# A change to a kernel

A Trainium2 kernel in Tile. Each change is traced through the code before it is run; then its result is given, and at the end why.

## The inputs

From the reference program:

~~~python
D_MODEL = 2048
BATCH = 1
SEQ = 256
DEPTH = 2
N_MIXERS = 2
N_MLSTM = (DEPTH + 1) // 2
N_GDN = DEPTH // 2
CHUNK = 64
EPS = 1e-6
ML_H = 4
ML_DV = D_MODEL // ML_H
ML_DQK = ML_DV // 2
GATE_SOFTCAP = 15.0
GK_H = 16
GV_H = 32
GD_K = 128
GD_V = 128
CONV_K = 4
MEM_LEN = 256
XA_H = 4
XA_DH = 128
D_FF = 4 * D_MODEL
ML_SPLITS = np.cumsum([ML_H * ML_DQK, ML_H * ML_DQK, ML_H * ML_DV, ML_H * ML_DV, ML_H]).tolist()
ML_IN = 2 * ML_H * ML_DQK + 2 * ML_H * ML_DV + 2 * ML_H
GDN_QKV = 2 * GK_H * GD_K + GV_H * GD_V
GDN_SPLITS = np.cumsum([GDN_QKV, GV_H * GD_V, GV_H]).tolist()
GDN_IN = GDN_QKV + GV_H * GD_V + 2 * GV_H
kernel_name = "hybrid_mlstm_gdn_memxattn_sandwich"
_drawn_inputs = setup_inputs
def setup_inputs(seed: int = 0) -> dict:
    key = jax.random.key(seed)
    ks = jax.random.split(key, 24)
    f32 = jnp.float32
    def nrm(k, shape, fan_in):
        return jax.random.normal(k, shape, f32) * (fan_in ** -0.5)
    def gain(k, shape):
        return 1.0 + 0.02 * jax.random.normal(k, shape, f32)
    dt = jnp.exp(jax.random.uniform(ks[20], (N_GDN, GV_H), f32) * (math.log(0.1) - math.log(0.001)) + math.log(0.001))
    return {
        "x": jax.random.normal(ks[0], (BATCH, SEQ, D_MODEL), f32),
        "mem": jax.random.normal(ks[1], (BATCH, MEM_LEN, D_MODEL), f32),
        "norm_g": gain(ks[2], (DEPTH, 6, D_MODEL)),
        "mem_norm_g": gain(ks[3], (D_MODEL,)),
        "w_mem_kv": nrm(ks[4], (D_MODEL, 2 * XA_H * XA_DH), D_MODEL),
        "w_xq": nrm(ks[5], (DEPTH, D_MODEL, XA_H * XA_DH), D_MODEL),
        "w_xo": nrm(ks[6], (DEPTH, XA_H * XA_DH, D_MODEL), XA_H * XA_DH),
        "w_up": nrm(ks[7], (DEPTH, D_MODEL, D_FF), D_MODEL),
        "w_down": nrm(ks[8], (DEPTH, D_FF, D_MODEL), D_FF),
        "mlstm_w_in": nrm(ks[9], (N_MLSTM, D_MODEL, ML_IN), D_MODEL),
        "mlstm_b_gates": jnp.concatenate([0.1 * jax.random.normal(ks[10], (N_MLSTM, ML_H), f32),
                                          3.0 + 3.0 * jax.random.uniform(ks[11], (N_MLSTM, ML_H), f32)], axis=-1),
        "mlstm_head_g": gain(ks[12], (N_MLSTM, ML_H * ML_DV)),
        "mlstm_w_out": nrm(ks[13], (N_MLSTM, ML_H * ML_DV, D_MODEL), ML_H * ML_DV),
        "gdn_w_in": nrm(ks[14], (N_GDN, D_MODEL, GDN_IN), D_MODEL),
        "gdn_conv_w": nrm(ks[15], (N_GDN, CONV_K, GDN_QKV), CONV_K),
        "gdn_a_log": jnp.log(jax.random.uniform(ks[16], (N_GDN, GV_H), f32, 1.0, 16.0)),
        "gdn_dt_bias": dt + jnp.log(-jnp.expm1(-dt)),
        "gdn_norm_g": gain(ks[17], (N_GDN, GD_V)),
        "gdn_w_out": nrm(ks[18], (N_GDN, GV_H * GD_V, D_MODEL), GV_H * GD_V),
    }
def setup_inputs(seed=0):
    import zlib
    import numpy as np
    out = dict(_drawn_inputs(seed))
    spreads = {}
    factors = {}
    for name, (base, spread) in spreads.items():
        noise = np.random.default_rng([zlib.crc32(name.encode()), seed]).standard_normal(out[name].shape)
        drawn = base * np.exp(spread * noise) if base else spread * noise
        out[name] = __import__('jax').numpy.asarray(drawn.astype(out[name].dtype))
    for name, factor in factors.items():
        out[name] = (out[name] * factor).astype(out[name].dtype)
    return out
~~~

## The kernel

This version passes the check below. Parts that the changes do not touch are left out, as marked.

~~~python
from contextlib import ExitStack
import concourse.bass as bass
from concourse import mybir
from concourse.masks import make_identity
from concourse._compat import with_exitstack
F32 = mybir.dt.float32
F32R = mybir.dt.float32r
AF = mybir.ActivationFunctionType
ALU = mybir.AluOpType
AX = mybir.AxisListType
PSUM = bass.MemoryType.PSUM
P = 128
T = 256
D = 2048
KB = D // P
UK = 4
UN = 512
# ... lines 18 to 20 left out
GV_H, GK_H = 32, 16
# ... lines 22 to 31 left out
class Weights:
# ... lines 33 to 38 left out
        self.first, self.n_pair, self.more, self.halves, self.last = 0, 0, None, 0, None
# ... lines 40 to 45 left out
    def add_pair(self, key, w, k0, n0, parts, whole):
        src = w[k0 : k0 + 2 * P, n0 : n0 + 2 * UN]
        self.plan += [(key, src, (part, whole)) for part in parts]
    def after(self, load):
        if self.last:
            self.tc.add_manual_dep(load.ins, self.last.ins.name, mybir.DependencyInfo(
                mybir.DependencyClass.NoSync, mybir.DependencyReason.DATA), reason="issue order")
        self.last = load
# ... lines 54 to 66 left out
        (rows_, raw), sums = self.rows, self.sums
# ... lines 68 to 98 left out
    def begin(self, place=None):
# ... lines 100 to 102 left out
        key, src, part = self.plan[self.done]
# ... lines 104 to 108 left out
        hi, lo, tiles, halves = [], [], [], []
# ... lines 110 to 120 left out
        for k0 in range(0, kb, hb):
# ... lines 122 to 128 left out
            def split(follow=None, k0=k0, raw=raw):
# ... lines 130 to 133 left out
                if kb == KB and n < P:
                    h_, l_ = ht[:, k0 : k0 + hb, 0:n], ht[:, k0 : k0 + hb, n : 2 * n]
# ... lines 136 to 145 left out
                h_, l_ = ht[:, k0 : k0 + hb, :n], lt[:, k0 : k0 + hb, :n]
# ... lines 147 to 165 left out
def trunk(ctx: ExitStack, tc, x, mem, norm_g, mem_norm_g, w_mem_kv, w_xq, w_xo, w_up, w_down,
# ... lines 167 to 169 left out
    V, S, G, PE = nc.vector, nc.scalar, nc.gpsimd, nc.tensor
# ... lines 171 to 173 left out
    acts = ctx.enter_context(tc.tile_pool(name="acts", bufs=1))
    tmp = ctx.enter_context(tc.tile_pool(name="tmp", bufs=2))
# ... lines 176 to 228 left out
        G.affine_select(out=m, in_=m, compare_op=op, fill=0.0, base=0, pattern=[[mult, P]], channel_multiplier=-mult)
# ... lines 230 to 233 left out
    def behind(ins, *others):
        for o in others:
            tc.add_manual_dep(ins.ins, o.ins.name, mybir.DependencyInfo(
                mybir.DependencyClass.NoSync, mybir.DependencyReason.DATA), reason="issue order")
# ... lines 238 to 250 left out
    def psum(name):
        return ps.tile([P, 512], F32, tag="ps", bufs=3, name=name)
    def acc(name):
        return ps.tile([P, 512], F32, tag="acc", bufs=5, name=name)
    def t256(name, bufs=4):
        return tmp.tile([P, T], F32, tag="t256", bufs=bufs, name=name)
# ... lines 257 to 275 left out
                junk = tmp.tile([P, 512], F32, tag="pair", bufs=3, name="junk")
# ... lines 277 to 287 left out
    def split_into(dst, src, scale=None):
# ... lines 289 to 302 left out
        for i, s_ in enumerate(parts):
# ... lines 304 to 310 left out
        S.activation(dst, src, AF.Sqrt, bias=bias, scale=scale)
        V.reciprocal(dst, dst)
    def spread(dst, col0, col1, other=None):
# ... lines 314 to 326 left out
    def prod_feat(key, srcs, n_fb, evac, wide=True, before=None, lead=None, apart=None, begun=None, slot=None):
        nk = len(srcs)
        by_token = lambda ap, t: ap.rearrange("p (h t x) -> p h t x", h=2, t=2)[:, :, t, :]
        for c0 in range(0, n_fb, 4):
            nf = min(4, n_fb - c0)
            accs, k, last_t = None, 0, first_m if begun else None
            if lead and c0 == 0:
                accs = [acc(f"{key}{f}") for f in range(nf)]
                units = [ws.take(key, 1) for _ in range(2)]
                for t in range(2):
                    for i, (hi, lo, kb, n) in enumerate(units):
                        for j in (0, 2, 1, 3):
                            s_ = srcs[i * UK + j]
# ... lines 340 to 348 left out
            while k < nk:
# ... lines 350 to 371 left out
                for f, j in order:
                    a, kk = accs[f], k + j
                    wh, wl = hi[j][:, f * P : f * P + fw], lo[j][:, f * P : f * P + fw]
                    if wide:
# ... lines 376 to 381 left out
                        m = PE.matmul(a[:fw, T:], wl, srcs[kk][:, 0:T], start=False, stop=(kk == nk - 1),
                                      skip_group_check=True)
# ... lines 384 to 393 left out
    def prod_tall(key, srcs, n_fb, evac, ahead=None, then=None, wide=False, slot=None):
        for f in range(n_fb):
            hi, lo, nk, n = ws.take(key, ahead)
            a = acc(f"{key}{f}")
            for k in range(nk):
                if wide:
                    PE.matmul(a, hi[k], srcs[k][:, :], start=(k == 0), stop=False, skip_group_check=True)
                    m = PE.matmul(a[:, T:], lo[k], srcs[k][:, 0:T], start=False, stop=(k == nk - 1),
                                  skip_group_check=True)
# ... lines 403 to 422 left out
        two = small.tile([2 * n, n], F32, tag="two" + key, bufs=1, name="two" + key)
# ... lines 424 to 430 left out
    def prod_tok(key, srcs, n_ch, evac, after=None, post=None, start=None, free=None, split=False, slot=None):
# ... lines 432 to 434 left out
        def fetch(i):
            c, k = steps[i]
            if k == 0:
                if start:
                    start(c)
                for t in range(2):
                    accs[c, t] = acc(f"{key}{c}_{t}")
            units[i] = ws.take(key, 2 if i == 0 and nk == UK else None)
# ... lines 443 to 461 left out
        for p_ in pairs:
            last = p_[-1] == len(steps) - 1
# ... lines 464 to 513 left out
    class Chunk:
        def __init__(self, c):
            self.c = c
        def __getitem__(self, at):
            p, t, s_ = at
# ... lines 519 to 552 left out
                self.made["row"] = spread_sb(self.tok, self.name + "_rb")
            return self.made["row"]
    class Post:
# ... lines 556 to 563 left out
        def load_gain(self, ch):
# ... lines 565 to 568 left out
            src = norm_g[self.l : self.l + 1, self.s, ch * 512 : (ch + 1) * 512]
# ... lines 570 to 593 left out
                    self.y3[t] = tmp.tile([P, 512], F32, tag="pair", bufs=3, name="y3")
# ... lines 595 to 620 left out
        def half(self, ch, t):
# ... lines 622 to 624 left out
            for i in (0, 2, 1, 3):
# ... lines 626 to 628 left out
                g_, d, s_ = gain(*self.nxt, kb), self.h[kb], banks[i // 2][:, i % 2 * P : (i % 2 + 1) * P]
# ... lines 630 to 690 left out
    ws.more = kv_stack.enter_context(tc.tile_pool(name="wmore", bufs=5))
# ... lines 692 to 700 left out
    first = []
# ... lines 702 to 729 left out
    last = []
# ... lines 731 to 761 left out
    prod_feat("k_m", mh, XA_H, lambda f, a: join(a, "km", dst=kmT[:, f, :]), begun=next_chunk)
# ... lines 763 to 775 left out
    def h_forms(h):
        j = len(forms)
        full = tmp.tile([P, 2, T], F32, tag="pair", bufs=3, name="full")
# ... lines 779 to 781 left out
        s_ = tmp.tile([P, 4, P], F32, tag="gain", name="ssum")
        if j < 4:
            hl = acts.tile([P, 2, 4, P], F32R, tag=f"y{j}", name=f"s{j}")
            h_, l_ = hl[:, 0], hl[:, 1]
        else:
            h_, l_ = (acts.tile([P, 4, P], F32R, tag=f"u{2 * j + i}", name=f"s{j}_{i}") for i in range(2))
        V.tensor_tensor(s_[:, 0], a21, a22, ALU.add)
        V.tensor_tensor(s_[:, 2], a11, a21, ALU.subtract)
        V.tensor_tensor(s_[:, 1], s_[:, 0], a11, ALU.subtract)
        V.tensor_tensor(s_[:, 3], a12, s_[:, 1], ALU.subtract)
        S.copy(h_, s_)
        V.tensor_tensor(l_, s_, h_, ALU.subtract)
        forms.append((h_, l_))
# ... lines 795 to 806 left out
    V.tensor_tensor(kmT, kmT, rm_b[:, None, :].to_broadcast([P, XA_H, T]), ALU.mult)
# ... lines 808 to 810 left out
    ws.more = None
    todo = [(2, 0), (2, 1), (3, 0), (3, 1)]
    def x_rest(c):
        if todo:
            k, t = todo.pop(0)
            xrms.add(xk[k][:, t, :], t, k)
    def mlstm(sc, h, rms, before):
        rs = Scales(rms.rstd, "ml")
        qk = [acts.tile([P, 2, T], F32, tag=f"u{f}", name=f"qk{f}") for f in range(8)]
        def ev_qk(f, s_, a):
            d, h_ = qk[f][:, s_, :], t256("h_qk")
            with tc.high_priority(offset=URGENT):
                S.copy(d, a[:, 0:T])
                S.copy(h_, a[:, T:])
            return nc.gpsimd.dma_start(d, h_, accum_op=ALU.add)
        vs = {}
        def keep_v(g, banks, part):
            if part == 0:
                vs.update((2 * g + i, sc.tile([P, 2, 512], F32, tag="v", bufs=4, name="v")) for i in range(2))
                vs["m"] = [tmp.tile([P, 512], F32, tag="pair", bufs=3, name=f"m{i}") for i in (1, 6, 7)]
            (c11, c21), (c12, c22) = ([vs[2 * g + i][:, t, :] for t in range(2)] for i in range(2))
            m1, m6, m7 = vs["m"]
            to = (m1, c11, c12, c22, m6, m7, c21)
            for i in ((0, 1, 2), (3, 4, 5, 6))[part]:
                vs["last"] = S.activation(to[i], banks[i], AF.Copy, scale=-1.0 if i == 6 else 1.0)
# ... lines 836 to 843 left out
        form = lambda i, j: tuple(s_[:, i, :] for s_ in forms[j])
# ... lines 845 to 853 left out
        p_ = raw_gates.pop()(end_q)
# ... lines 855 to 857 left out
        S.activation(th, gz, AF.Tanh, scale=1.0 / CAP)
# ... lines 859 to 867 left out
        for f in range(4, KB):
            hi, lo, nk, _ = ws.take("qk")
            a = psum("qk")
            for k in range(nk):
                PE.matmul(a, hi[k], h[k][:, :], start=(k == 0), stop=False, skip_group_check=True)
            for k in range(nk):
                PE.matmul(a[:, T:], lo[k], h[k][:, 0:T], start=False, stop=(k == nk - 1), skip_group_check=True)
            joined = ev_qk(f % 8, f // 8, a)
            for _ in range(1 if f < 11 else 2):
                if rest:
                    d, a = rest.pop(0)
                    behind(nc.gpsimd.dma_start(d, a, accum_op=ALU.add), joined)
            for g, j, part in v_after[f]:
                if (j, part) == (0, 0):
                    banks = [acc(f"m{i}") for i in range(5)] + [psum(f"m{i}") for i in range(5, 7)]
# ... lines 883 to 896 left out
        pm, rds, ls, dms, sums = {}, {}, {}, {}, {}
# ... lines 898 to 900 left out
        at = []
        def mm(*a, **kw):
            behind(PE.matmul(*a, **kw), at[0])
        def sums_of(hd):
            l0, l1 = ls[hd] = t256("l0"), sc.tile([P, P], F32, tag="l1", name="l1")
# ... lines 906 to 908 left out
        def decay(hd):
            (l0, l1), ep = ls.pop(hd), psum("ep")
            mm(ep[:, 0:P], tri_gt, l0[:, 0:P], start=True, stop=False, skip_group_check=True)
            mm(ep[:, P : 2 * P], tri_gt, l1, start=False, stop=False, skip_group_check=True)
            mm(ep[:, 2 * P : 3 * P], tri_gt, l0[:, P:], start=False, stop=False, skip_group_check=True)
            mm(ep[:, 2 * P : 3 * P], ones, l1, start=False, stop=True, skip_group_check=True)
# ... lines 915 to 919 left out
        def scores(hd):
            sp, dm = psum("sp"), dms.pop(hd)
            for blk, st, tt in ((0, 0, 0), (1, 1, 1), (2, 0, 1)):
                for f in range(2):
                    mm(sp[:, blk * P : (blk + 1) * P], qk[hd * 2 + f][:, 1, st * P : (st + 1) * P],
                       qk[hd * 2 + f][:, 0, tt * P : (tt + 1) * P], start=(blk == 0 and f == 0),
                       stop=(f == 1), skip_group_check=True)
# ... lines 927 to 930 left out
        def denom(hd):
            dp = psum("dp")
            for t, blks in ((0, (0,)), (1, (2, 1))):
                for i, b in enumerate(blks):
                    mm(dp[:, 2 * t : 2 * t + 2], pm[hd][:, b, :], ones[:, 0:2], start=(i == 0), stop=(i == len(blks) - 1))
# ... lines 936 to 943 left out
        def scale_v(hd):
            for t in range(2):
                v = vs[hd][:, t, :]
                behind(S.activation(v, v, AF.Copy, scale=rs.tok[:, t : t + 1]), vs["last"])
        def values(hd, f0):
            if f0 == 0:
                sums[hd] = sc.tile([P, T], F32, tag="hs", name="hs")
            for f in (f0, f0 + 1):
                v, c, np_ = vs[hd], f * P, psum("np")
                mm(np_[:, 0:T], v[:, 0, c : c + P], pm[hd][:, 0:3:2, :], start=True, stop=False, skip_group_check=True)
                mm(np_[:, P:T], v[:, 1, c : c + P], pm[hd][:, 1, :], start=False, stop=True, skip_group_check=True)
                S.copy(num[hd][:, f, :], np_[:, 0:T])
                add_square(sums[hd], num[hd][:, f, :], f == 0, V)
        def norm(hd):
            cb = sums[hd, "cb"] = sc.tile([P, 2], F32, tag="cb", name="cb")
            rd_ = rds.pop(hd)
            V.tensor_tensor(cb, token_sums([sums.pop(hd)], "hs", at[0]), rd_, ALU.mult)
# ... lines 961 to 963 left out
        def scale_num(hd):
            cb, cp = sums.pop((hd, "cb")), psum("cp")
# ... lines 966 to 993 left out
        post.more = more
        prod_tok(key, y, 4, lambda ch, t, a: post.take(ch, t, a, plus), post=post, free=free)
        return post.advance()
    def cross(sc, l, lead):
# ... lines 998 to 1003 left out
        prs, sums, soft, then = [], [], [], {}
# ... lines 1005 to 1009 left out
        def ev_q(f, b):
            qT = sc.tile([P, T], F32, tag="xq", name="xq")
            join(b, "xq", dst=qT)
            sp = psum("xs")
# ... lines 1014 to 1032 left out
        def attend(f):
            tp = psum("xt")
# ... lines 1035 to 1038 left out
            S.copy(prT, tp.rearrange("p (m t) -> p m t", m=2))
            op = psum("xop")
# ... lines 1041 to 1045 left out
        for halves, others in ((lead.units[1][1:], soft[0]), (ws.begin(), done[1])):
            for half in halves:
                for ins, other in zip(half(), others):
                    behind(ins, other)
# ... lines 1050 to 1052 left out
        def held(a, v):
            behind(a, split_a)
            behind(v, split_v)
# ... lines 1056 to 1062 left out
    class Half:
# ... lines 1064 to 1067 left out
        def evac(self, f, b):
            if f % 4 == 0:
                self.full = self.mp.tile([P, 4, T], F32, tag="u32", bufs=2, name="u32")
            full, h_ = self.full[:, f % 4, :], t256("h_up")
            with tc.high_priority(offset=URGENT):
                S.copy(full, b.t[:, 0:T])
                self.copied = a = S.copy(h_, b.t[:, T:])
# ... lines 1075 to 1083 left out
        def flush(cls, other=None, n=FK):
            now, cls.late = cls.late[:n], cls.late[n:]
            for half, f, all_ in now:
                full = all_[:, f % 4, :]
                a = S.activation(full, full, AF.Relu)
                if other:
                    behind(a, other)
# ... lines 1091 to 1094 left out
        def combos(self, half, all_):
            a = all_.rearrange("p (j i) (t x) -> p j i t x", j=2, t=2)
            (a11, a21), (a12, a22) = ([a[:, :, i, t, :] for t in range(2)] for i in range(2))
            s_ = self.mp.tile([P, 4, 2, P], F32, tag="ssum", name="ssum")
            i = (1, 0, 1, 2, 0, 1, 2, 0, 1, 2, 0, 1, 0, 1)[self.made]
            h_, l_ = (acts.tile([P, 4, 2, P], F32R, tag=f"y{2 + n}", name=f"s{n}") if i == 2 else
                      self.mp.tile([P, 4, 2, P], F32R, tag=f"s{n}{i}", name=f"s{n}") for n in range(2))
            Half.made += 1
            V.tensor_tensor(s_[:, 0], a21, a22, ALU.add)
            V.tensor_tensor(s_[:, 2], a11, a21, ALU.subtract)
            V.tensor_tensor(s_[:, 1], s_[:, 0], a11, ALU.subtract)
            V.tensor_tensor(s_[:, 3], a12, s_[:, 1], ALU.subtract)
            S.copy(h_, s_)
            V.tensor_tensor(l_, s_, h_, ALU.subtract)
            self.forms.append((h_, l_))
        def form(self, i, j):
            h_, l_ = self.forms[j // 2]
            return h_[:, i, j % 2, :], l_[:, i, j % 2, :]
# ... lines 1113 to 1115 left out
    def mlp(l, lead):
        mp_stack = ExitStack()
        mp = ws.tsum = mp_stack.enter_context(tc.tile_pool(name="mp", bufs=1))
# ... lines 1119 to 1121 left out
        prod_feat("up", h, FK, cur.evac, lead=lead)
# ... lines 1123 to 1127 left out
        def send(count, after=None, copied=None):
            for i, n, st in pending[:count]:
                if copied:
                    behind(S.copy(st[:1, 0, 0:1], st[:1, 0, 0:1]), copied)
                known = [k in written for k in range(i, i + n)]
                written.update(range(i, i + n))
                for k, m in ((0, n),) if len(set(known)) == 1 else ((k, 1) for k in range(n)):
                    d = nc.gpsimd.dma_start(sums_d[:, i + k : i + k + m, :], st[:, k : k + m, :],
                                            **(dict(accum_op=ALU.add) if known[k] else {}))
                    if after:
                        behind(d, after)
            del pending[:count]
        def keep(i, tiles, tag=None):
# ... lines 1141 to 1143 left out
            else:
                st = tmp.tile([P, 1, 512], F32, tag="pair", bufs=3, name="kept")
            for q, b in enumerate(tiles):
                S.copy(st[:, q, :], b)
            store(i, n, st)
        def keep_group(g, banks, part):
# ... lines 1150 to 1152 left out
            elif part == 0:
# ... lines 1154 to 1159 left out
        def keep_plain(ch, t, a):
            st = tmp.tile([P, 1, 512], F32, tag="pair", bufs=3, name="kept")
# ... lines 1162 to 1165 left out
            S.copy(st[:, 0, :], a)
            store({(0, 0): 8, (1, 0): 9, (1, 1): 12}[ch, t], 1, st)
            if t and ch:
                V.tensor_tensor(minus[0], minus[0], st, ALU.add)
                store(13, 1, minus.pop())
# ... lines 1171 to 1186 left out
        def half_sums():
            c11, c21, c12, c22 = (y[2 + ch][:, t, :] for ch in range(2) for t in range(2))
            one, two = (tmp.tile([P, 512], F32, tag="gain", name=f"m{i}") for i in (1, 6))
# ... lines 1190 to 1201 left out
            m7 = tmp.tile([P, 512], F32, tag="gain", name="m7")
# ... lines 1203 to 1210 left out
        for c in range(NQ - 1):
            full, half, end = c in FULL, c == FULL[-1] + 1, c == NQ - 2
            nxt = Half(mp, (c + 1) % 2, not end, not end)
            for f in range(FK):
                hi, lo, nk, _ = ws.take("up")
                a = psum("up")
                for k in range(nk):
                    PE.matmul(a, hi[k], h[k][:, :], start=(k == 0), stop=False, skip_group_check=True)
                for k in range(nk):
                    PE.matmul(a[:, T:], lo[k], h[k][:, 0:T], start=False, stop=(k == nk - 1), skip_group_check=True)
# ... lines 1221 to 1225 left out
                elif pending:
                    send(1, copied=nxt.copied)
                if end and f == 4:
                    y.update(zip((0, 1), new_y(0)))
                    kept = [tmp.tile([P, 512], F32, tag="pair", bufs=3, name=f"m{i}") for i in range(7) if i in (0, 4, 5)]
# ... lines 1231 to 1239 left out
                if j == 0 and parts[0] == 0:
                    banks = [acc(f"m{i}") for i in range(5)] + [psum(f"m{i}") for i in range(5, 7)]
# ... lines 1242 to 1272 left out
        def last(ch, t, a):
# ... lines 1274 to 1279 left out
        prod_tok("down", u, 4, last, split=True)
# ... lines 1281 to 1284 left out
        S.activation(e, a, AF.Exp, scale=-1.0)
# ... lines 1286 to 1295 left out
    def gdn(g0, lead):
        h, rms = lead.h, lead.x_rms
        at_d = tc.dram_tile([GV_H // 4, P, 6, 4, P], F32, name="at_d")
# ... lines 1299 to 1302 left out
        v_d = tc.dram_tile([GV_H // 4, P, 2, 512], F32, name="v_d")
# ... lines 1304 to 1306 left out
        nrk = g0.tile([P, 2, GK_H], F32, name="nrk")
        bq = g0.tile([P, 2, GK_H], F32, name="bq")
        def conv(ch, a, dst):
            pad = gp.tile([P, 3 + T], F32, tag="pad", bufs=4, name="pad")
            G.memset(pad[:, 0:3], 0.0)
# ... lines 1312 to 1314 left out
            c = t256("cv")
# ... lines 1316 to 1318 left out
            S.activation(dst, c, AF.Silu)
# ... lines 1320 to 1324 left out
        def store_v(c):
            for t in range(2):
                vp = psum("vp")
# ... lines 1328 to 1330 left out
                S.copy(o_, vp)
                nc.gpsimd.dma_start(v_d[c, :, t, :], o_)
        gp_stack = ExitStack()
        gp = gp_stack.enter_context(tc.tile_pool(name="gp", bufs=1))
        with tc.tile_pool(name="gd1", bufs=1) as sc:
            dtb = sc.tile([P, 32], F32, name="dtb")
            nc.scalar.dma_start(dtb, gdn_dt_bias[0:1].to_broadcast([P, 32]))
            na = sc.tile([P, 32], F32, name="na")
            nc.scalar.dma_start(na, gdn_a_log[0:1].to_broadcast([P, 32]))
            z = sc.tile([P, 2, 64], F32, name="ab_z")
            def gates():
                p_ = prod_few("ab", h)
# ... lines 1343 to 1349 left out
                for t in range(2):
                    V.scalar_tensor_tensor(g[:, t, :], z[:, t, 32:64], -1.0, na, ALU.mult, ALU.mult)
                p_ = psum("suf")
# ... lines 1353 to 1367 left out
            def load_rows(grp):
                rows_of[grp] = []
                for tt in range(2):
                    r_ = acts.tile([P, 4, P], F32, tag=f"u{8 + grp % 2 * 2 + tt}", name="grow")
                    src = g_d[grp * 4 : grp * 4 + 4, tt * P : (tt + 1) * P]
                    nc.gpsimd.dma_start(r_, src.unsqueeze(0).to_broadcast([P, 4, P]))
                    rows_of[grp].append(r_)
            def decays(grp, other):
                dm = [acts.tile([P, 2, 3, P], F32, tag=f"y{grp % 2 * 2 + i}", name="gdm") for i in range(2)]
                gr = rows_of.pop(grp)
                for kh in range(2):
                    for v2 in range(2):
                        hh = kh * 2 + v2
                        hv = grp * 4 + hh
                        for tt in range(2):
                            behind(V.tensor_scalar(dm[kh][:, v2, tt, :], gr[tt][:, hh, :], cum[:, tt, hv : hv + 1],
                                                   cml[:, tt, hv : hv + 1], ALU.min, ALU.subtract), other)
                        behind(V.tensor_scalar(dm[kh][:, v2, 2, :], gr[1][:, hh, :], sufb[:, hv : hv + 1], None,
                                               ALU.add), other)
                    S.activation(dm[kh], dm[kh], AF.Exp)
                if grp + 2 < GV_H // 4:
                    load_rows(grp + 2)
                return dm
            qks, rks, later = {}, {}, []
            def prod_q(c):
# ... lines 1393 to 1397 left out
                if c:
                    prod_tall("gq", h, 4, ev, wide=True, slot=lambda m: turn(m, later.pop(0) if later else []))
                else:
                    prod_feat("gq", h, 4, ev, lead=lead)
                    behind(S.activation(na, na, AF.Exp), lead.last_a)
# ... lines 1403 to 1405 left out
            def turn(m, todo):
                at_m[:] = [m]
                while todo:
                    do, *args = todo.pop(0)
                    do(*args)
            def g_mm(*a, **kw):
                behind(PE.matmul(*a, **kw), at_m[0])
# ... lines 1413 to 1416 left out
            def l2_sums(c, i0):
                sp = l2["sp"] = l2["sp"] if i0 else psum("l2")
                for i in (i0, i0 + 1):
                    sq = l2.pop(i)
# ... lines 1421 to 1429 left out
                V.tensor_scalar(nrk[:, :, c * 4 : c * 4 + 4], rk, -1.0, None, ALU.mult)
# ... lines 1431 to 1434 left out
                gdms[2 * c + g] = decays(2 * c + g, ends[0]), g0.tile([P, 6, 4, P], F32, tag="at", name="at")
            def pair(c, g, kh):
                grp = 2 * c + g
                dm, at = gdms[grp]
                i = g * 2 + kh
                t_, rk = qks[grp // 2][i], rks[grp // 2]
                gm = sc.tile([P, 2, 3, P], F32, tag="gm", bufs=2, name="gm")
                p0, p1 = psum("g0"), psum("g1")
                g_mm(p0, t_[:, 0, 0:P], t_.rearrange("p a t -> p (a t)"), start=True, stop=True)
                g_mm(p1[:, 0:T], t_[:, 0, P:], t_[:, :, P:], start=True, stop=True)
# ... lines 1445 to 1450 left out
                for v2 in range(2):
                    hh = kh * 2 + v2
                    ends[:] = [V.tensor_tensor(at[:, :, hh, :].rearrange("p (a b) i -> p a b i", a=2), gm,
                                               dm[kh][:, v2, :, :][:, None, :, :].to_broadcast([P, 2, 3, P]), ALU.mult)]
                if kh == 0:
                    return
                nc.gpsimd.dma_start(at_d[grp], at)
                for tt in range(2):
                    base = (tt * GV_H + grp * 4) * 2
                    for b in range(4):
                        r_ = slice(b * 32, b * 32 + 32)
                        nc.gpsimd.dma_start(a_d[base : base + 8, b % 2].rearrange("(g c) j i -> c j g i", c=2)[b // 2],
                                            at[r_, tt, :, r_])
            def early_z(c):
# ... lines 1465 to 1468 left out
                turns = [[(squares_of, c, 0)], [], [], [(l2_sums, c, 0), (squares_of, c, 2)], [(l2_sums, c, 2)],
                         [(decay, c, 0), (pair, c, 0, 0)], [(pair, c, 0, 1)], [(decay, c, 1), (pair, c, 1, 0)],
                         [(pair, c, 1, 1)]]
# ... lines 1472 to 1474 left out
                prod_tok("gz", h, 1, ev, slot=lambda m: turn(m, turns.pop(0)))
# ... lines 1476 to 1480 left out
                    cum, cml, sufb = gates()
                    load_rows(0)
                    load_rows(1)
                early_z(c)
            prod_v(0, lambda m: turn(m, later.pop(0) if later else []))
            prod_v(1)
            store_v(0)
            p_ = psum("rkT")
            PE.transpose(p_[:32, 0:P], nrk.rearrange("p t h -> p (t h)"), ident)
            rkt = sc.tile([32, P], F32, name="rkt")
            V.tensor_scalar(rkt, p_[:32, 0:P], -1.0, None, ALU.mult)
            for v2 in range(2):
                nc.gpsimd.dma_start(rk_d[:, v2, :], rkt)
        with tc.tile_pool(name="gd2", bufs=1) as sc:
            def solve():
                rki = sc.tile([P, 2, 1, 32], F32, name="rki")
                nc.gpsimd.dma_start(rki, rk_d.rearrange("r v (c i) -> (r v c) i", c=2))
                tm = sc.tile([P, 2, 32, 32], F32, name="tm")
                tn = [acts.tile([P, 32, 32], F32, tag=f"y{2 + i}", name="tnt") for i in range(2)]
                clear = G.memset(tm, 0.0)
                G.memset(tm.rearrange("p s c i -> p s (c i)")[:, :, 0:1024:33], 1.0)
                work = g0.tile([P, 2560], F32, tag="at", name="solve_w")
                am = work[:, 0:2048].rearrange("p (s j i) -> p s j i", s=2, j=32)
                pv = work[:, 2048:].rearrange("p (s c) -> p s c", s=2)
                d_ = nc.gpsimd.dma_start(work[:, 0:2048], a_d.rearrange("p s j i -> p (s j i)"))
                behind(clear, d_)
                after = yield
                behind(V.tensor_tensor(am, am, rki.to_broadcast([P, 2, 32, 32]), ALU.mult), after)
                for s in range(31):
                    n, w = 31 - s, s + 1
                    p_ = pv[:, :, 0 : w * n].rearrange("p s (c i) -> p s c i", i=n)
                    m = V.tensor_tensor(p_, tm[:, :, 0:w, s : s + 1].to_broadcast([P, 2, w, n]),
                                        am[:, :, s : s + 1, s + 1 :].to_broadcast([P, 2, w, n]), ALU.mult)
                    behind(m, after)
                    V.tensor_tensor(tm[:, :, 0:w, s + 1 :], tm[:, :, 0:w, s + 1 :], p_, ALU.subtract)
                    after = yield
                nc.gpsimd.dma_start(t_d, tm)
                for i in range(2):
                    V.tensor_copy(tn[i], tm[:, i].rearrange("p c i -> p i c"))
                    nc.gpsimd.dma_start(tn_d[:, i], tn[i])
            solver = solve()
            next(solver)
            for c in range(2, 8):
                prod_v(c)
                n = steps.get(c, 0)
                try:
                    for i in range(n):
                        solver.send(padded[i * 4 // n - 4])
                except StopIteration:
                    pass
                store_v(c - 1)
# ... lines 1532 to 1560 stand in the diff
                    nc.gpsimd.dma_start(zss[grp], z_d[grp - 4])
            def together(m, first):
                if first:
                    behind(m, first)
                return first or m
# ... lines 1566 to 1620 stand in the diff
                        for hh in range(4):
                            PE.matmul(cp[:, hh * P : (hh + 1) * P], aa[:, 2, hh, :], w[:, 0, hh * P : (hh + 1) * P],
                                      start=(hh == 0), stop=(hh == 3), skip_group_check=True)
                        for kh in range(2):
                            s_ = slice(kh * T, kh * T + T)
                            hk = grp * 2 + kh
                            V.scalar_tensor_tensor(vt[:, 1, s_], cp[:, s_], nrk[:, 1, hk : hk + 1], vt[:, 1, s_],
                                                   ALU.mult, ALU.add)
                        load_ab(grp + 1, 0)
                    wp = psum("wp")
                    for hh in range(4):
                        PE.matmul(wp[:, hh * P : (hh + 1) * P], tf[:, tt, hh, :], vt[:, tt, hh * P : (hh + 1) * P],
                                  start=(hh == 0), stop=(hh == 3), skip_group_check=True)
                    S.copy(w[:, tt, :], wp)
                ops = []
                ss = sc.tile([P, 2, 4], F32, tag="ss", bufs=2, name="ss")
                for tt in range(2):
                    op = psum("op")
                    for hh in range(4):
                        for st in range(tt + 1):
                            PE.matmul(op[:, hh * P : (hh + 1) * P], aq[:, 1 if st else tt * 2, hh, :],
                                      w[:, st, hh * P : (hh + 1) * P], start=(hh == 0 and st == 0),
                                      stop=(hh == 3 and st == tt), skip_group_check=True)
                    sq = tmp.tile([P, 4, P], F32, tag="pair", bufs=3, name="osq")
                    S.activation(sq, op.rearrange("p (h e) -> p h e", h=4), AF.Square)
                    V.tensor_reduce(ss[:, tt, :], sq, AX.X, ALU.add)
                    ops.append(op)
                load_ab(grp + 1, 1)
                for tt in range(2):
                    sv = ss[:, tt, :].rearrange("p (k v) -> p k v", k=2)
                    V.scalar_tensor_tensor(sv, sv, 1.0 / 128, bq[:, tt, grp * 2 : grp * 2 + 2].unsqueeze(2).to_broadcast(
                        [P, 2, 2]), ALU.mult, ALU.add)
                S.sqrt(ss, ss)
                V.reciprocal(ss, ss)
                for tt in range(2):
                    for hh in range(4):
                        s_ = slice(hh * P, (hh + 1) * P)
                        V.scalar_tensor_tensor(zs[:, tt, s_], ops[tt][:, s_], ss[:, tt, hh : hh + 1], zs[:, tt, s_],
                                               ALU.mult, ALU.mult)
                tps, lead_ = [psum("otp") for _ in range(2)], None
                for i in (3, 1, 2, 0):
                    for t in (1, 0):
                        lead_ = together(PE.transpose(tps[i % 2][:, i // 2 * T + t * P : i // 2 * T + (t + 1) * P],
                                                      zs[:, t, i * P : (i + 1) * P], ident), lead_)
                for i in (3, 2, 1, 0):
                    split_into(ys[i], tps[i % 2][:, i // 2 * T : (i // 2 + 1) * T], cols[:, COL_GDN : COL_GDN + 1])
                load_z(grp + 1)
            def gate(g4):
                zs = acts.tile([P, 2, 512], F32, tag=f"y{g4 % 2}", name="zs")
                prod_tok("gz", h, 1, lambda ch, t, a: S.activation(zs[:, t, :], a, AF.Silu, scale=rs.tok[:, t : t + 1]))
                return zs
# ... lines 1672 to 1681 left out
            def later(ch):
                core(4 + ch, zss.pop(4 + ch), y2[ch * 4 : ch * 4 + 4])
# ... lines 1684 to 1686 left out
    for l in range(2):
        if l == 0:
            with tc.tile_pool(name="ml", bufs=2) as sc:
                y, post = mlstm(sc, h0, xrms, x_rest)
            ts_stack.close()
        else:
            ws.first = 400
            with tc.tile_pool(name="g0", bufs=1) as g0:
                y, post = gdn(g0, lead)
            ws.first = 0
        with tc.tile_pool(name="wx", bufs=1) as wx:
            key, free = (("g_out", (("u", 8), ("u", 0))), ("m_out", (("h", 8), ("u", 0))))[l == 0]
            lead = out_proj(key, y, post, free, l == 1, wx)
            with tc.tile_pool(name="xa", bufs=2) as sc:
# ... lines 1701 to 1721 left out
~~~

## The check

Each version is built for the chip and then run in the instruction-level simulator with its race detector on. The run must end, and the outputs must be finite and agree with the reference within bounds. A version can fail by a data race, a semaphore race, a deadlock, NaN or inf, wrong values, a read of memory that it has not written, or a refusal by the build. The simulator fills memory that was never written with NaN and refuses most reads of bytes that still belong to an earlier tile. Tile gives a tile its slot at its first write; tiles of one tag take their slots in the order in which the code first writes them, while other ready work may be reordered; a deadlock over slots is found when the kernel is built. The race detector takes semaphore waits and drains, with what follows from them, as order. Queue order serves between TensorE's matmuls and transposes, except in the row-tile case below; on another engine it does not order a compute instruction's write after an earlier compute instruction's read, whatever the distance. It also counts as data races, when nothing orders them, two engines on one PSUM bank and 32-partition quadrant, reads included; two matmuls from different row tiles of one tiling mode into one bank and quadrant; and two Pool instructions in which different Q7 cores both read or both write the same 16 partitions, the cores being counted from each operand's start partition. A wait on an engine's compute instruction covers its earlier compute instructions. Most reads of SBUF or PSUM bytes last written under another tensor's name are refused, padding included.

## Change 1, to the kernel above

~~~diff
--- before.py
+++ after.py
@@ -1532,29 +1532,49 @@
         gp_stack.close()
         with tc.tile_pool(name="gd3", bufs=1) as sc:
             tfs = [sc.tile([P, 2, 4, P], F32, name=f"tf{i}") for i in range(2)]
-            tns = [sc.tile([P, 2, 4, 64], F32, name=f"tn{i}") for i in range(2)]
+            tls, x32s = ([sc.tile([P, 4, 32], F32, name=f"{n}{i}") for i in range(2)] for n in ("tl", "x32_"))
+            tns = [sc.tile([P, 4, 64], F32, name=f"tn{i}") for i in range(2)]
             for tf, tn in zip(tfs, tns):
                 G.memset(tf, 0.0)
-                G.memset(tn[0:32, :, :, 32:], 0.0)
+                for c2 in range(2):
+                    G.memset(tn[c2 * 64 : c2 * 64 + 32, :, 32:], 0.0)
+            B = [slice(b * 32, b * 32 + 32) for b in range(4)]
+            nr32, nr64 = (sc.tile([P, GK_H], F32, name=f"nr{n}") for n in (32, 64))
+            for dst, tt, b in ((1, 0, 1), (3, 0, 3), (2, 1, 1), (0, 1, 3)):
+                V.tensor_copy(nr32[B[dst]], nrk[B[b], tt, :])
+            V.tensor_copy(nr64[64:, :], nrk[64:, 0, :])
+            V.tensor_copy(nr64[0:64, :], nrk[64:, 1, :])
             ab = g0.tile([P, 6, 4, P], F32, tag="at", name="ab")
+            x64s = [ab[:, 1, i * 2 : i * 2 + 2, :].rearrange("p a (b i) -> p (a b) i", b=2) for i in range(2)]
             half = [slice(c2 * 64, c2 * 64 + 64) for c2 in range(2)]
             vs, zss = {}, {}
             def load(grp):
                 vs[grp] = sc.tile([P, 2, 512], F32, tag="vt", bufs=2, name="vt")
-                tf, tn = tfs[grp % 2], tns[grp % 2]
+                tf, tn, tl, x32, x64 = (t[grp % 2] for t in (tfs, tns, tls, x32s, x64s))
+                fetch = nc.gpsimd.dma_start
+                for c2 in range(2):
+                    fetch(x32[B[3 - 2 * c2]], at_d[grp][B[2 * c2], 1, :, B[2 * c2 + 1]])
+                fetch(x64[64:], at_d[grp][0:64, 1, :, 64:])
                 for tt in range(2):
                     base = (tt * GV_H + grp * 4) * 2
                     for c2 in range(2):
                         for i in range(2):
-                            r_, c_ = slice(c2 * 64 + i * 32, c2 * 64 + i * 32 + 32), slice(i * 32, i * 32 + 32)
+                            b = c2 * 2 + i
                             t_, n_ = (d[base : base + 8, i].rearrange("(g c) j i -> c j g i", c=2)[c2] for d in (t_d, tn_d))
-                            nc.gpsimd.dma_start(tf[r_, tt, :, r_], t_)
-                            if c2 == 0 or i == 0:
-                                nc.gpsimd.dma_start(tn[r_, tt, :, c_], n_)
-                nc.gpsimd.dma_start(vs[grp], v_d[grp])
+                            if i == 0:
+                                fetch(tl[B[3 - b if tt else b]], n_)
+                            elif tt:
+                                fetch(x32[B[3 - b]], t_)
+                            if c2 == 0:
+                                fetch(tn[B[tt * 2 + i], :, B[i]], n_)
+                            elif tt:
+                                fetch(x64[B[i], :, B[i]], t_)
+                            fetch(tf[B[b], tt, :, B[b]], t_)
+                fetch(vs[grp], v_d[grp])
             def load_ab(grp, i):
                 if grp < GV_H // 4:
-                    nc.gpsimd.dma_start(ab[:, i * 3 : i * 3 + 3], at_d[grp][:, i * 3 : i * 3 + 3])
+                    s_ = slice(3, 6) if i else slice(0, 3, 2)
+                    nc.gpsimd.dma_start(ab[:, s_], at_d[grp][:, s_])
             def load_z(grp):
                 if 4 <= grp < GV_H // 4:
                     zss[grp] = sc.tile([P, 2, 512], F32, tag="zs", name="zs")
@@ -1566,55 +1586,63 @@
             def core(grp, zs, ys):
                 if grp + 1 < GV_H // 4:
                     load(grp + 1)
-                vt, tf, tn = vs.pop(grp), tfs[grp % 2], tns[grp % 2]
+                vt = vs.pop(grp)
+                tf, tn, tl, x32, x64 = (t[grp % 2] for t in (tfs, tns, tls, x32s, x64s))
                 aa, aq = ab[:, 0:3], ab[:, 3:6]
                 w = vt
-                q1 = [slice(c2 * 64, c2 * 64 + 32) for c2 in range(2)]
-                q2 = [slice(c2 * 64 + 32, c2 * 64 + 64) for c2 in range(2)]
+                at_p = []
+                def mm(out, l_, r_, first, last):
+                    m = PE.matmul(out, l_, r_, start=first, stop=last, skip_group_check=True)
+                    behind(m, *at_p)
+                    at_p[:] = [m]
+                def scaled(name, src, nr, n):
+                    na_ = t256(name)
+                    V.tensor_tensor(na_[:, 0 : 4 * n].rearrange("p (k i) -> p k i", k=2),
+                                    src[:, 0 : 4 * n].rearrange("p (k i) -> p k i", k=2),
+                                    nr[:, grp * 2 : grp * 2 + 2].unsqueeze(2).to_broadcast([P, 2, 2 * n]), ALU.mult)
+                    return na_
                 np_ = psum("np")
-                for tt in range(2):
-                    for hh in range(4):
-                        for c2 in range(2):
-                            c = (tt * 4 + hh) * 32
-                            PE.matmul(np_[q2[c2], c : c + 32], aa[q1[c2], tt, hh, q2[c2]], tn[q1[c2], tt, hh, 0:32],
-                                      start=(tt == 0 and hh == 0), stop=(tt == 1 and hh == 3), skip_group_check=True)
-                na_ = t256("na")
-                for c2 in range(2):
-                    V.tensor_tensor(na_[q2[c2]].rearrange("p (t k i) -> p t k i", t=2, k=2),
-                                    np_[q2[c2], 0:T].rearrange("p (t k i) -> p t k i", t=2, k=2),
-                                    nrk[q2[c2], :, grp * 2 : grp * 2 + 2].unsqueeze(3).to_broadcast([32, 2, 2, 64]),
-                                    ALU.mult)
-                xp, lead_ = psum("xp"), None
-                for tt in range(2):
-                    for hh in range(4):
-                        c = (tt * 4 + hh) * 32
-                        at_end = dict(start=(tt == 0 and hh == 0), stop=(tt == 1 and hh == 3), skip_group_check=True)
-                        for c2 in (1, 0):
-                            t2 = tf[q2[c2], tt, hh, q2[c2]]
-                            lead_ = together(PE.matmul(xp[q1[c2], c : c + 32], na_[q2[c2], c : c + 32], t2, **at_end), lead_)
-                        together(PE.matmul(xp[q2[0], c : c + 32], tf[q2[0], tt, hh, q2[0]], na_[q2[0], c : c + 32], **at_end),
-                                 lead_)
-                x4 = lambda r_: xp[r_, 0:T].rearrange("p (t h i) -> p t h i", t=2, h=4)
-                V.tensor_copy(tn[q2[0], :, :, 0:32], x4(q2[0]))
-                for c2 in range(2):
-                    S.copy(tf[q1[c2], :, :, q2[c2]], x4(q1[c2]))
+                for hh in range(4):
+                    c, ends_ = slice(hh * 32, hh * 32 + 32), (hh == 0, hh == 3)
+                    for c2 in range(2):
+                        mm(np_[B[2 - 2 * c2], c], x32[B[3 - 2 * c2], hh, :], tl[B[3 - 2 * c2], hh, :], *ends_)
+                    for c2 in range(2):
+                        mm(np_[B[2 * c2 + 1], c], aa[B[2 * c2], 0, hh, B[2 * c2 + 1]], tl[B[2 * c2], hh, :], *ends_)
+                na_ = scaled("na", np_, nr32, 32)
+                at_p.clear()
+                xp = psum("xp")
+                for hh in range(4):
+                    c, d, first, last = slice(hh * 32, hh * 32 + 32), slice(P + hh * 32, P + hh * 32 + 32), hh == 0, hh == 3
+                    up = lambda b: tf[B[b], 0, hh, B[b]]
+                    mm(xp[B[1], c], na_[B[0], c], x32[B[0], hh, :], first, False)
+                    mm(xp[B[2], c], na_[B[3], c], up(3), first, False)
+                    mm(xp[B[0], c], na_[B[1], c], up(1), first, last)
+                    mm(xp[B[3], c], na_[B[2], c], x32[B[2], hh, :], first, last)
+                    mm(xp[B[1], d], up(1), na_[B[1], c], False, last)
+                    mm(xp[B[2], d], x32[B[2], hh, :], na_[B[2], c], False, last)
+                x4 = lambda b, o=0: xp[B[b], o : o + P].rearrange("p (h i) -> p h i", h=4)
+                V.tensor_copy(tn[B[1], :, 0:32], x4(1, P))
+                V.tensor_copy(tn[B[3], :, 0:32], x4(2, P))
+                V.tensor_copy(tf[B[2], 0, :, B[3]], x4(2))
+                V.tensor_copy(x64[B[0], :, B[1]], x4(1))
+                V.tensor_copy(tf[B[2], 1, :, B[3]], x4(1))
+                S.copy(tf[B[0], 0, :, B[1]], x4(0))
+                S.copy(tf[B[0], 1, :, B[1]], x4(3))
                 np_ = psum("np")
                 xp = psum("xp")
+                at_p.clear()
+                for hh in range(4):
+                    c, ends_ = slice(hh * 64, hh * 64 + 64), (hh == 0, hh == 3)
+                    mm(np_[half[0], c], x64[half[1], hh, :], tn[half[1], hh, :], *ends_)
+                    mm(np_[half[1], c], aa[half[0], 0, hh, half[1]], tn[half[0], hh, :], *ends_)
+                na_ = scaled("na", np_, nr64, 64)
+                at_p.clear()
+                for hh in range(4):
+                    c, ends_ = slice(hh * 64, hh * 64 + 64), (hh == 0, hh == 3)
+                    mm(xp[half[1], c], na_[half[0], c], x64[half[0], hh, :], *ends_)
+                    mm(xp[half[0], c], na_[half[1], c], tf[half[1], 0, hh, half[1]], *ends_)
                 for tt in range(2):
-                    for hh in range(4):
-                        c = (tt * 4 + hh) * 64
-                        PE.matmul(np_[half[1], c : c + 64], aa[half[0], tt, hh, half[1]], tn[half[0], tt, hh, :],
-                                  start=(tt == 0 and hh == 0), stop=(tt == 1 and hh == 3), skip_group_check=True)
-                na_ = tmp.tile([P, 512], F32, tag="pair", bufs=3, name="na")
-                V.tensor_tensor(na_[half[1]].rearrange("p (t k i) -> p t k i", t=2, k=2),
-                                np_[half[1]].rearrange("p (t k i) -> p t k i", t=2, k=2),
-                                nrk[half[1], :, grp * 2 : grp * 2 + 2].unsqueeze(3).to_broadcast([64, 2, 2, P]), ALU.mult)
-                for tt in range(2):
-                    for hh in range(4):
-                        c = (tt * 4 + hh) * 64
-                        PE.matmul(xp[half[0], c : c + 64], na_[half[1], c : c + 64], tf[half[1], tt, hh, half[1]],
-                                  start=(tt == 0 and hh == 0), stop=(tt == 1 and hh == 3), skip_group_check=True)
-                S.copy(tf[half[0], :, :, half[1]], xp[half[0]].rearrange("p (t h i) -> p t h i", t=2, h=4))
+                    S.copy(tf[half[0], tt, :, half[1]], xp[half[tt], 0:T].rearrange("p (h i) -> p h i", h=4))
                 for tt in range(2):
                     if tt == 1:
                         cp = psum("cp")
~~~

### Trace

1. The diff in order.
 - tl and x32 are new tiles [P,4,32], two each, in gd3. tn shrinks from [P,2,4,64] to [P,4,64]. The memsets now cover tf and the tn rows B0 and B2, columns 32 to 63.
 - nr32 and nr64 are new [P,16] tiles filled from nrk by VectorE copies.
 - x64s are views [P,4,64] of slot 1 of `ab`, one per group parity.
 - `load` fetches the extra blocks. `load_ab(grp, 0)` now writes slots 0 and 2 only.
 - `core` replaces the two block-inverse stages. `mm` chains the matmuls of each stage with `behind`; np_ and xp are PSUM banks of tag "ps".
 - The last copies write tf[half[0], tt] from both halves of xp.

2. Space. Per partition the tn pair falls from 2×2048 B to 2×1024 B. The tl and x32 pairs add 4×512 B, which equals the saving of 2048 B. nr32 and nr64 add 128 B before padding. Growth is small, and na_ leaves "pair" for "t256".

3. nr copies. (dst, tt, b) = (1,0,1), (3,0,3), (2,1,1), (0,1,3) fill all four quadrants of nr32. nr64 gets rows 64 to 127 from tt=0 and rows 0 to 63 from nrk[64:,1]. Each copy has one SBUF input, so the start-quadrant matter for two inputs does not arise. All rows read by `scaled` are written.

4. x32. `fetch(x32[B[3 - 2 * c2]], ...)` writes B3 and B1. With tt=1, i=1, b=1 writes x32[B2] and b=3 writes x32[B0]. All 128 rows × 4 × 32 are covered, in 32×4×32 shapes on both sides. tl: tt=0 writes B0 and B2; tt=1 with b=0 and b=2 writes B3 and B1. This closes fully written.

5. tn. c2=0 writes B0 and B1 (tt=0), B2 and B3 (tt=1) on the diagonal. The memsets zero rows B0 and B2, columns 32:. Rows B1 and B3, columns 0:32, come from x4(1,P) and x4(2,P). Every byte read as tn[half[c2]] has a writer.

6. x64. Rows 64 to 127 come from `fetch(x64[64:], ...)`. In rows 0 to 63, `fetch(x64[B[i], :, B[i]], t_)` writes (B0, cols 0:32) and (B1, cols 32:64). `V.tensor_copy(x64[B[0], :, B[1]], x4(1))` writes (B0, cols 32:64). Who writes (B1, cols 0:32)? `ab` gets no memset; `load_ab` skips slot 1 through `slice(0, 3, 2)`; the printed hunks have no other writer. The reader is `mm(xp[half[1], c], na_[half[0], c], x64[half[0], hh, :], *ends_)`, which streams partitions 0 to 63 and all 64 columns. In tf the matching corner is zero by `G.memset(tf, 0.0)`; here it is unwritten under `ab`, and the bytes in that slot last belonged to "solve_w". Calls of `load` and `load_ab` for group 0 are in the lines left out, but no printed line gives that corner a writer.

7. First stage, np_. Per hh: np_[B2] from x32 at B3, np_[B0] from B1, np_[B1] from aa at B0, np_[B3] from B2. The question is whether two row tiles meet in one bank and quadrant. Each output quadrant has one row tile for all four hh: B0 has row tile 32, B1 has 0, B2 has 96, B3 has 64. K start partitions of each operand pair agree. start at hh=0 clears only its own quadrant, and the Trainium skill's PSUM page gives the clear as bank × written quadrants. Closed.

8. `scaled("na", np_, nr32, 32)` reads 128 columns as (2,64) per key head, two value heads of 32 each, with one PSUM input and one SBUF input. That is legal for VectorE, and it waits for np_ as a cross-engine dependency.

9. Second stage, xp. For hh=0 the order is:
 - xp[B1, 0:32] from operands at B0, row tile 0, start.
 - xp[B2, 0:32] from B3, row tile 96, start.
 - xp[B0, 0:32] from B1, row tile 32, start.
 - xp[B3, 0:32] from B2, row tile 64, start.
 - xp[B1, 128:160] from `up(1)`, operands at B1, row tile 32, no start.
 - xp[B2, 128:160] from x32[B2], row tile 64, no start.
 So quadrant B1 of xp's bank takes writes from row tiles 0 and 32, and quadrant B2 from 96 and 64, all with K=32 and M=32, one tiling mode. The flags are sound: the first write clears the quadrant's bits, and columns 128 on find clear bits and overwrite.

10. Does anything order these pairs? `behind(m, *at_p)` adds a NoSync edge, which fixes issue order only. No semaphore wait for the first matmul's completion stands between the first and fifth matmul: the inputs (na_, tf, x32) do not depend on it, and all six are on TensorE. The Trainium skill's PSUM page says that two TensorE writes from different row tiles of one tiling mode into one bank × quadrant raise the collision error. Queue order is the accepted order except across row tiles. The columns differ, 0:32 against 128:160, but the bank and quadrant rule does not depend on columns.

11. Middle and last trips. At hh=2, xp[B1, 64:96] from row tile 0 follows xp[B1, 160:192] of hh=1 from row tile 32, again with only the chain. At hh=3 the pair recurs. The removed code gave each xp quadrant one row tile: B0 and B1 from operands at B1, B2 from B3. So the new d-column products bring the sharing in.

12. The 64-row stage. np_[half0] comes from half1 rows and np_[half1] from half0; xp likewise. One row tile per quadrant holds, so only the x64 corner of step 6 matters there.

13. The copies after xp. VectorE reads quadrants B1 and B2, ScalarE reads B0 and B3; Tile serializes two engines on one tensor's bank. tf[B0, 1, :, B1] takes x4(3), and tf[B2, 1, :, B3] takes x4(1), with partitions 32 wide. Legal.

14. Weighing. Two faults stand. The row-tile pairs in xp's quadrants B1 and B2 occur in core(0) on every schedule, since nothing but issue order separates them. The x64 corner read in the same call comes later, after the second np_ and its scaling. The forecast is that the row-tile conflict is met first, as a data race, with the unwritten corner as the next candidate if the simulator's refusal should be reported ahead of the detector.

Verdict before the run: it fails with a data race (chance of passing: 4 in 100).

### Result

The version failed with a data race.

~~~text
PsumBankConflict: PSUM bank conflict (core 0): PE WRITE(xp_17056) and the earlier PE WRITE(xp_17056) both use PSUM bank 6, partitions 32-63, and nothing orders them: the earlier instruction is PE instruction #9079 and engine PE is only synchronized with PE instructions through #9067. PSUM collision: two Tensor Engine matmuls from different row tiles (stationary operands at SBUF partitions 0 and 32, tiling mode 32x32) write the same PSUM bank quadrant (partitions 32-63 and 32-63) without ordering. The PE array runs different row tiles of one tiling mode concurrently; on trn2 this is NRT error 1004 (PSUM_COLLISION) at 4 or more fp32 columns per matmul and silently wrong sums at 1-2 columns.
Prior Instruction I-17057 :  PE Matmult wait:S[Activation_49]>=1764 out=[dt.float32@xp_17056_set+16384:[[512, 32], [1, 32]]] in=[dt.float32@x32_0_16793_set:[[128, 32], [1, 32]], dt.float32@na_17054_set:[[256, 32], [1, 32]]] start_tensor_calc=True stop_tensor_calc=False tile_size=(32, 32) tile_position=(0, 32) 
Current Instruction I-17061 :  PE Matmult out=[dt.float32@xp_17056_set+16512:[[512, 32], [1, 32]]] in=[dt.float32@na_17054_set+8192:[[256, 32], [1, 32]], dt.float32@tf0_16789_set+32800:[[1024, 32], [1, 32]]] start_tensor_calc=False stop_tensor_calc=False tile_size=(32, 32) tile_position=(32, 32) 
~~~

## Why change 1 failed

Another version passed the same check. Against the failing version:

~~~diff
--- before.py
+++ after.py
@@ -1546,6 +1546,8 @@
             V.tensor_copy(nr64[0:64, :], nrk[64:, 1, :])
             ab = g0.tile([P, 6, 4, P], F32, tag="at", name="ab")
             x64s = [ab[:, 1, i * 2 : i * 2 + 2, :].rearrange("p a (b i) -> p (a b) i", b=2) for i in range(2)]
+            for x64 in x64s:
+                G.memset(x64[B[1], :, 0:32], 0.0)
             half = [slice(c2 * 64, c2 * 64 + 64) for c2 in range(2)]
             vs, zss = {}, {}
             def load(grp):
@@ -1614,15 +1616,16 @@
                 for hh in range(4):
                     c, d, first, last = slice(hh * 32, hh * 32 + 32), slice(P + hh * 32, P + hh * 32 + 32), hh == 0, hh == 3
                     up = lambda b: tf[B[b], 0, hh, B[b]]
-                    mm(xp[B[1], c], na_[B[0], c], x32[B[0], hh, :], first, False)
-                    mm(xp[B[2], c], na_[B[3], c], up(3), first, False)
+                    mm(xp[B[1], c], na_[B[0], c], x32[B[0], hh, :], first, last)
+                    mm(xp[B[2], c], na_[B[3], c], up(3), first, last)
                     mm(xp[B[0], c], na_[B[1], c], up(1), first, last)
                     mm(xp[B[3], c], na_[B[2], c], x32[B[2], hh, :], first, last)
-                    mm(xp[B[1], d], up(1), na_[B[1], c], False, last)
-                    mm(xp[B[2], d], x32[B[2], hh, :], na_[B[2], c], False, last)
-                x4 = lambda b, o=0: xp[B[b], o : o + P].rearrange("p (h i) -> p h i", h=4)
-                V.tensor_copy(tn[B[1], :, 0:32], x4(1, P))
-                V.tensor_copy(tn[B[3], :, 0:32], x4(2, P))
+                    mm(np_[B[1], d], up(1), na_[B[1], c], first, last)
+                    mm(np_[B[2], d], x32[B[2], hh, :], na_[B[2], c], first, last)
+                x4 = lambda b: xp[B[b], 0:P].rearrange("p (h i) -> p h i", h=4)
+                n4 = lambda b: np_[B[b], P:T].rearrange("p (h i) -> p h i", h=4)
+                V.tensor_copy(tn[B[1], :, 0:32], n4(1))
+                V.tensor_copy(tn[B[3], :, 0:32], n4(2))
                 V.tensor_copy(tf[B[2], 0, :, B[3]], x4(2))
                 V.tensor_copy(x64[B[0], :, B[1]], x4(1))
                 V.tensor_copy(tf[B[2], 1, :, B[3]], x4(1))
~~~

In the stage that fills `xp`, `mm(xp[B[1], c], na_[B[0], c], x32[B[0], hh, :], first, False)` writes partitions 32-63 with operands at partition 0. Four calls later `mm(xp[B[1], d], up(1), na_[B[1], c], False, last)` writes the same quadrant with operands at partition 32. These are I-17057 and I-17061: tile positions (0, 32) and (32, 32). The outputs start at elements 16384 and 16512, which are columns 0 and 128 of one bank. `mm` adds only NoSync edges, so issue order is all that separates them, and PE is synchronized only through #9067, before #9079.

The deciding rule stands in the message and in the Trainium skill's PSUM page: TensorE writes from different row tiles of one tiling mode into one bank and quadrant need ordering, and separate columns do not help.

The repair sends the `d` products to `np_[B[1], d]` and `np_[B[2], d]`. There they again follow other row tiles (0 and 96), but those earlier writes fill the `np_` that `scaled` reads to make `na_`, which the new products read. That data wait is real order, and `xp` keeps one row tile per quadrant, so this is a cure. The restarted bits cost nothing, because columns 0:128 were already read.

A chip may be harmed where the two overlap in time: the page gives error 1004 from 4 columns up, and these have 32. Not run.

The trace in hindsight. The forecast was right. Steps 9 and 10 decided it: two row tiles in quadrant B1, and a chain that fixes issue order only. The result settles that the NoSync chain does not count as order. It names only the B1 pair; the B2 pair (row tiles 96 and 64) follows by the same reading and is likely. Step 6's second fault, the unwritten rows B1, columns 0:32 of `x64`, is not shown by this run. The passing version does not have it: `G.memset(x64[B[1], :, 0:32], 0.0)` writes that corner. Step 6 noted left-out calls of `load`, but its finding did not rest on them.

To carry over. When a change adds small matmuls into a PSUM bank already in use, list for each 32-partition quadrant the operands' start partitions; two different ones in one tiling mode need a real wait or an explicit drain between the writes, which a NoSync issue-order chain does not give.
